# A change to a kernel

A Trainium2 kernel in raw Bass. Each change is traced through the code before it is run; then its result is given, and at the end why.

## The inputs

From the reference program:

~~~python
D_MODEL = 2048
BATCH = 1
SEQ = 256
DEPTH = 2
DEC_BATCH = 1
DEC_SEQ = 64
PAST_LEN = 256
CHUNK = 64
N_A = (DEPTH + 1) // 2
N_C = DEPTH // 2
EPS = 1e-6
RET_HEADS = 8
RET_DK = 128
RET_DV = 128
RET_WIDTH = RET_HEADS * RET_DV
POOL_WINDOWS = (2, 4, 8, 16)
POOL_GROUPS = 4
POOL_WIDTH = D_MODEL // 2
POOL_GROUP_DIM = POOL_WIDTH // POOL_GROUPS
POOL_BUF = max(POOL_WINDOWS) - 1
IN_A = 2 * RET_HEADS * RET_DK + 2 * RET_WIDTH + POOL_WIDTH
ML_HEADS = 8
ML_DK = 128
ML_DV = 256
ML_QK = ML_HEADS * ML_DK
ML_V = ML_HEADS * ML_DV
ML_CONV = 4
IN_C = 2 * ML_QK + 2 * ML_V + 2 * ML_HEADS
D_FF = 5632
FFN_CONV = 3
kernel_name = 'streaming_retention_pool_mlstm_convffn'
_drawn_inputs = setup_inputs
def setup_inputs(seed: int = 0) -> dict:
    key = jax.random.key(seed)
    ks = iter(jax.random.split(key, 40))
    nrm = lambda shape, scale: scale * jax.random.normal(next(ks), shape, jnp.float32)
    return {
        'x_prompt': nrm((BATCH, SEQ, D_MODEL), 1.0),
        'x_sample': nrm((DEC_BATCH, DEC_SEQ, D_MODEL), 1.0),
        'state_ret': nrm((N_A, DEC_BATCH, RET_HEADS, RET_DK, RET_DV), 0.3),
        'cache_pool': nrm((N_A, DEC_BATCH, POOL_BUF, POOL_WIDTH), 1.0),
        'state_mlstm_C': nrm((N_C, DEC_BATCH, ML_HEADS, ML_DK, ML_DV), 0.3),
        'state_mlstm_n': nrm((N_C, DEC_BATCH, ML_HEADS, ML_DK), 0.3),
        'state_mlstm_m': nrm((N_C, DEC_BATCH, ML_HEADS), 1.0),
        'cache_mlstm_conv': nrm((N_C, DEC_BATCH, ML_CONV - 1, 2 * ML_QK), 1.0),
        'cache_ffn_conv': nrm((DEPTH, DEC_BATCH, FFN_CONV - 1, D_FF), 1.0),
        'norm_mix': 1.0 + nrm((DEPTH, D_MODEL), 0.02),
        'norm_ffn': 1.0 + nrm((DEPTH, D_MODEL), 0.02),
        'norm_final': 1.0 + nrm((D_MODEL,), 0.02),
        'w_in_a': nrm((N_A, D_MODEL, IN_A), D_MODEL ** -0.5),
        'w_pool': nrm((N_A, POOL_GROUPS, POOL_GROUP_DIM, POOL_GROUP_DIM), POOL_GROUP_DIM ** -0.5),
        'pool_scale': 1.0 + nrm((N_A, POOL_WIDTH), 0.1),
        'w_out_a': nrm((N_A, RET_WIDTH + POOL_WIDTH, D_MODEL), (RET_WIDTH + POOL_WIDTH) ** -0.5),
        'w_in_c': nrm((N_C, D_MODEL, IN_C), D_MODEL ** -0.5),
        'conv_c_w': nrm((N_C, ML_CONV, 2 * ML_QK), 0.5),
        'conv_c_b': nrm((N_C, 2 * ML_QK), 0.01),
        'b_i': nrm((N_C, ML_HEADS), 0.1),
        'b_f': jnp.linspace(3.0, 6.0, ML_HEADS, dtype=jnp.float32)[None, :] + nrm((N_C, ML_HEADS), 0.1),
        'ml_norm': 1.0 + nrm((N_C, ML_V), 0.02),
        'w_out_c': nrm((N_C, ML_V, D_MODEL), ML_V ** -0.5),
        'w_up': nrm((DEPTH, D_MODEL, D_FF), D_MODEL ** -0.5),
        'w_gate': nrm((DEPTH, D_MODEL, D_FF), D_MODEL ** -0.5),
        'ffn_conv_w': nrm((DEPTH, FFN_CONV, D_FF), 0.6),
        'ffn_conv_b': nrm((DEPTH, D_FF), 0.01),
        'w_down': nrm((DEPTH, D_FF, D_MODEL), D_FF ** -0.5),
    }
def setup_inputs(seed=0):
    import zlib
    import numpy as np
    out = dict(_drawn_inputs(seed))
    spreads = {}
    factors = {'norm_final': 2.91, 'ml_norm': 7.11, 'ffn_conv_b': 7.157}
    for name, (base, spread) in spreads.items():
        noise = np.random.default_rng([zlib.crc32(name.encode()), seed]).standard_normal(out[name].shape)
        drawn = base * np.exp(spread * noise) if base else spread * noise
        out[name] = __import__('jax').numpy.asarray(drawn.astype(out[name].dtype))
    for name, factor in factors.items():
        out[name] = (out[name] * factor).astype(out[name].dtype)
    return out
~~~

## The kernel

This version passes the check below. Parts that the changes do not touch are left out, as marked.

~~~python
from contextlib import ExitStack, contextmanager
import numpy as np
import concourse.bass as bass
from concourse import mybir
F32 = mybir.dt.float32
F32R = mybir.dt.float32r
ALU = mybir.AluOpType
ACT = mybir.ActivationFunctionType
P = 128
D_MODEL, SEQ, DEC_SEQ, PAST_LEN = 2048, 256, 64, 256
T = SEQ + DEC_SEQ
HEADS, DK = 8, 128
RET_DV, ML_DV = 128, 256
POOL_WIDTH, POOL_GROUPS, POOL_BUF = 1024, 4, 15
ML_CONV, FFN_CONV = 4, 3
D_FF, EPS = 5632, 1e-6
KT = D_MODEL // P
FT = D_FF // P
BLOCKS = (16, 16, 12)
RING = 4
UK, UM = 4, 2
UW = UK * UM * P
AHEAD = RING - 1
U_HEADS = 0
# ... lines 25 to 32 left out
UNITS = U_FFN1 + FFN_UNITS
PR_HEADS = 0
PR_POOL = PR_HEADS + HEADS * 2
# ... lines 36 to 38 left out
PR_GATES = PR_FFN0 + FFN_PAIRS
PR_ML = PR_GATES + 1
# ... lines 41 to 43 left out
class Layout:
    def __init__(self):
        self.at, self.width = {}, 0
    def add(self, name, width):
# ... lines 48 to 51 left out
COL = Layout()
# ... lines 53 to 58 left out
CON = Layout()
# ... lines 60 to 63 left out
class Count:
    def __init__(self, sem):
        self.sem, self.base, self.n, self.i, self.per = sem, 0, 0, None, 0
    def inc(self, ins):
        ins.then_inc(self.sem, 1)
        self.n += 1
# ... lines 70 to 84 left out
class Unit:
    def __init__(self, first, i=None, per=0):
        assert per % RING == 0
        self.first, self.i, self.per = first, i, per
        self.slot = first % RING
    def plus(self, k):
        return Unit(self.first + k, self.i, self.per)
    def number(self, add=0):
        return self.first + add if self.i is None else self.i * self.per + (self.first + add)
    def turn(self, scale, add):
        known = self.first // RING * scale + add
        return known if self.i is None else self.i * (self.per // RING * scale) + known
    @property
    def exists(self):
        return self.first < UNITS
def trunk_kernel(nc, x_in, weights, w_pool_in, cols_in, consts_in, ret_tables_in, ret_state_in, ml_state_in,
                 y_out, ret_out, pool_out, c_out, m_out, conv_out, ffn_out):
    with ExitStack() as ctx:
        def sb(name, width, dt=F32, parts=P):
            return ctx.enter_context(nc.sbuf_tensor(name, [parts, width], dt))
        def sem(name):
            return ctx.enter_context(nc.semaphore(name))
        x = sb("x", KT * T)
        a_hi, a_lo = sb("a_hi", KT * T, F32R), sb("a_lo", KT * T, F32R)
        b_hi, b_lo = sb("b_hi", KT * T, F32R), sb("b_lo", KT * T, F32R)
        raw = sb("raw", RING * UW)
        w_hi, w_lo = sb("w_hi", RING * UW, F32R), sb("w_lo", RING * UW, F32R)
        cols = sb("cols", COL.width)
        con = sb("con", CON.width)
        rt = sb("rt", T)
# ... lines 115 to 117 left out
        WORK = 11400
        work = sb("work", WORK)
        used = [0]
        def piece(width, restart=False):
            if restart:
                used[0] = 0
            at = used[0]
            used[0] += width
            assert used[0] <= WORK, used
            return work[:, at:at + width]
        EXT = POOL_BUF + SEQ + POOL_BUF + DEC_SEQ
        SC = SEQ + P + DEC_SEQ
        w_pool = piece(2048, restart=True)
# ... lines 131 to 144 stand in the diff
        pool_a, pool_b = (work[:, heads_only + n * EXT:heads_only + (n + 2) * EXT] for n in (0, 2))
        pooled = piece(2 * T)
        pool_rows = piece(8 * 2 * POOL_BUF)
        QE = 3 + SEQ + 3 + DEC_SEQ
        QW = QE - 3
# ... lines 150 to 175 left out
        def two(ap, width=T):
            return ap.rearrange("p (m t) -> p m t", m=2)
        def tile(ap, t):
            return ap[:, bass.ds(t * T, T)]
        def tiles(ap, t):
            return ap[:, bass.ds(t * T, 2 * T)]
        def col(name, i=0, at=0):
            return cols[:, bass.ds(i + (COL[name] + at), 1)]
        ident, ones = con[:, CON["ident"]:CON["ident"] + P], con[:, CON["ones"]:CON["ones"] + P]
        eps, eps4 = con[:, CON["eps"]:CON["eps"] + 1], con[:, CON["eps4"]:CON["eps4"] + 1]
        late = con[:, CON["late"]:CON["late"] + SEQ]
        gb = ctx.enter_context(nc.psum_tensor("gb", [P, 4, 512], F32))
        ab = ctx.enter_context(nc.psum_tensor("ab", [P, 4, 512], F32))
        def bank(b, m):
            return gb[:, 2 * b + m, 0:T]
        def banks(b):
            return gb[:, 2 * b:2 * b + 2, 0:T]
        def both(ap):
            return ap.unsqueeze(1).to_broadcast([P, 2, T])
# ... lines 195 to 211 stand in the diff
        pooled_ready, pool_summed, pool_hi = sems("pooled_ready pool_summed pool_hi")
        conv_ready, up_ready, f_ready, gelu_ready, up_hi = sems("conv_ready up_ready f_ready gelu_ready up_hi")
        gates_dve, gates_act, gates_turned, gates_tok = sems("gates_dve gates_act gates_turned gates_tok")
        qk_conv, g_masked, late_ready, ml_intra, vm_tok_ready, ml_state, ml_var, ml_y, ml_b_ready, qk_silu = sems(
            "qk_conv g_masked late_ready ml_intra vm_tok_ready ml_state ml_var ml_y ml_b_ready qk_silu")
        m_spread, ml_scores, vm_turned, ml_summed, ml_sq_sum = sems(
            "m_spread ml_scores vm_turned ml_summed ml_sq_sum")
        qk_tanh_ready, em_ready, dw_ready, num_sq_ready, ml_std, o_tanh_ready, ml_y_hi = sems(
            "qk_tanh_ready em_ready dw_ready num_sq_ready ml_std o_tanh_ready ml_y_hi")
        y_ready, = sems("y_ready")
# ... lines 222 to 230 left out
        def _(sp):
            def load(u):
                if u.i is not None or u.first >= RING:
                    sp.wait_ge(lo_ready, u.number(1 - RING))
                sp.dma_start(raw[:, u.slot * UW:(u.slot + 1) * UW],
                             weights[bass.ds(u.number(), 1)].rearrange("o p n -> p (o n)"))\
                    .then_inc(raw_loaded[u.slot], 16)
            def loads(first, count):
                with sp.Fori(0, count // RING) as i:
                    for j in range(RING):
# ... lines 241 to 253 stand in the diff
            for j in range(4, 16):
                load(Unit(j))
            with sp.Fori(1, HEADS) as h:
                for j in range(4):
                    load(Unit(8 + j, h, 8))
                sp.wait_ge(ret_intra, h)
                sp.dma_start(ret_table, head_row(ret_tables_in, h)).then_inc(ret_table_loaded, 16)
                for j in range(4, 8):
                    load(Unit(8 + j, h, 8))
                sp.wait_ge(ret_state, h)
                sp.dma_start(head_row(ret_out, h - 1), s_new).then_inc(ret_stored, 16)
                sp.dma_start(ret_s0, head_row(ret_state_in, h)).then_inc(ret_s0_loaded, 16)
            first = U_HEADS + HEADS * 8 + 8
            loads(first, 8)
            sp.wait_ge(ret_state, HEADS)
            sp.dma_start(ret_out[HEADS - 1], s_new).then_inc(ret_stored, 16)
            loads(first + 8, U_FFN0 + 32 - first - 8)
            sp.wait_ge(b_ready, 2 * HEADS)
            sp.dma_start(pool_out, pool_rows).then_inc(rows_stored, 16)
# ... lines 273 to 275 left out
            sp.dma_start(c_in, ml_state_in[0]).then_inc(c_loaded, 16)
            with sp.Fori(1, HEADS) as h:
                for j in range(12):
                    load(Unit(U_ML + j, h, 12))
                sp.wait_ge(ml_state, h)
                sp.dma_start(head_row(c_out, h - 1), c_new).then_inc(c_stored, 16)
                sp.dma_start(c_in, head_row(ml_state_in, h)).then_inc(c_loaded, 16)
            loads(U_OUTC, 12)
            sp.wait_ge(ml_state, HEADS)
            sp.dma_start(c_out[HEADS - 1], c_new).then_inc(c_stored, 16)
            sp.dma_start(conv_out, conv_rows).then_inc(rows_stored, 16)
            sp.dma_start(m_out, g_m[0:HEADS, 0:2]).then_inc(rows_stored, 16)
            loads(U_OUTC + 12, UNITS - U_OUTC - 12)
            sp.wait_ge(f_ready, FT)
            sp.dma_start(ffn_out, ffn_rows[:]).then_inc(rows_stored, 16)
            for g in range(4):
                sp.wait_ge(y_ready, g + 1)
                sp.dma_start(y_out[:, g * 4 * T:(g + 1) * 4 * T], z[:, g * 4 * T:(g + 1) * 4 * T])\
                    .then_inc(y_stored, 16)
            sp.wait_ge(ret_stored, 16 * HEADS)
            sp.wait_ge(c_stored, 16 * HEADS)
            sp.wait_ge(rows_stored, 16 * 4)
            sp.wait_ge(y_stored, 16 * 4)
        @block.gpsimd
        def _(pool):
            step = Count(pool_step)
            def add_square(t, sem_, at):
                pool.wait_ge(pool_step, step.value())
                pool.wait_ge(sem_, at)
                pool.wait_ge(cols_loaded, 16)
# ... lines 306 to 326 stand in the diff
            squares(4, PR_END - KT // 2, KT // 2 - 1)
        @block.tensor
        def _(pe):
            def unit(u, kg, groups, hi, lo, b, taken=None, outs=UM):
                pe.wait_ge(lo_ready, u.number(1))
                if kg == 0 and taken is not None:
                    pe.wait_ge(pair_taken, taken)
                for m in range(outs):
                    for k in range(UK):
                        at = u.slot * UW + (k * outs + m) * P
                        t = (kg * UK + k) * T
                        for n, (w, v) in enumerate(((w_hi, hi), (w_hi, lo), (w_lo, hi))):
                            last = nc.tensor.matmul(bank(b, m), w[:, at:at + P], v[:, t:t + T],
                                                    start=kg == k == n == 0,
                                                    stop=kg == groups - 1 and k == UK - 1 and n == 2)
# ... lines 342 to 349 stand in the diff
                    last = small(ab[:, 0, 0:T], ones, part, start=n == 0, stop=n == len(parts) - 1)
                last.then_inc(norm_sum, 1)
            def turn(out, src, width, parts=P):
                return nc.tensor.transpose(out, src, ident[0:parts, 0:parts])
            def ret_scores_of(h):
                pe.wait_ge(qk_ready, h + 1)
                for n in range(3):
                    w = P if n < 2 else DEC_SEQ
                    turn(ab[0:w, 0, n * P:(n + 1) * P], k_t[:, n * P:n * P + w], w)
                small(ab[:, 2, 0:SEQ], k_t[:, 0:P], q_t[:, 0:SEQ])
                small(ab[:, 2, SEQ:SEQ + P], k_t[:, P:SEQ], q_t[:, P:SEQ])
                small(ab[0:DEC_SEQ, 2, SEQ + P:SC], k_t[:, SEQ:T], q_t[:, SEQ:T]).then_inc(ret_scores, 1)
            def ret_turn_v(h):
                pe.wait_ge(pair_taken, h * 2 + 2)
                for n in range(3):
                    w = P if n < 2 else DEC_SEQ
                    last = turn(ab[0:w, 1, n * P:(n + 1) * P], v_t[:, n * P:n * P + w], w)
                last.then_inc(v_turned, 1)
            def ret_sums(h):
                pe.wait_ge(v_tok_ready, h + 1)
                pe.wait_ge(ret_intra, h + 1)
                pe.wait_ge(ret_s0_loaded, h * 16 + 16)
                small(ab[:, 3, 0:SEQ], v_tok[:, 0:P], s_t[:, 0:SEQ], stop=False)
                small(ab[:, 3, P:SEQ], v_tok[:, P:2 * P], s_t[:, SEQ:SEQ + P], start=False)
                small(ab[:, 3, SEQ:T], v_tok[0:DEC_SEQ, 2 * P:3 * P], s_t[0:DEC_SEQ, SEQ + P:SC], stop=False)
                small(ab[:, 3, SEQ:T], ret_s0, q_dec, start=False)
                small(ab[:, 0, 0:P], k_tok[:, 0:P], v_tok[:, 0:P], stop=False)
                small(ab[:, 0, 0:P], k_tok[:, P:2 * P], v_tok[:, P:2 * P], start=False)
                small(ab[:, 0, P:2 * P], k_tok[0:DEC_SEQ, 2 * P:3 * P], v_tok[0:DEC_SEQ, 2 * P:3 * P])\
                    .then_inc(ret_summed, 1)
            def ret_square_sum(h):
                pe.wait_ge(ret_sq, h + 1)
                small(ab[:, 1, 0:T], ones, o_sq).then_inc(ret_sq_sum, 1)
            def pool_product(j):
                pe.wait_ge(pooled_ready, j + 1)
                pe.wait_ge(b_ready, HEADS + 2 * j)
                for m in range(2):
                    for c in range(2):
                        at = (2 * (POOL_GROUPS - 1 - j) + c) * 2 * P + m * P
                        last = small(ab[:, 2 + m, 0:T], w_pool[:, at:at + P], pooled[:, c * T:(c + 1) * T],
                                     start=c == 0, stop=c == 1)
                last.then_inc(pool_summed, 1)
            def ret_tail(h, j):
                if j == 1:
                    ret_turn_v(h)
                if j == 2:
# ... lines 396 to 421 stand in the diff
                    j = 4 * p + kg
                    unit(Unit(U_POOL + j), kg, 4, a_hi, a_lo, p % 2, PR_POOL + p - 1)
                    ret_tail(HEADS - 1, j)
                    if j in (7, 10, 14):
# ... lines 426 to 491 left out
            def ml_turn_v(h):
                pe.wait_ge(pair_taken, h * 3 + (PR_ML + 2))
                pe.wait_ge(em_ready, h * 2 + 2)
                for e in range(2):
                    for n in range(3):
# ... lines 497 to 499 left out
                        last = turn(out, vm_t[:, e * T + n * P:e * T + n * P + w], w)
# ... lines 501 to 525 left out
            def ml_head(h, i):
                for j in range(12):
                    q, kg = divmod(j, 4)
                    u = Unit(U_ML + j) if i is None else Unit(U_ML + 12 + j, i, 12)
                    taken = PR_ML + q - (q > 0) if i is None else i * 3 + (PR_ML + 3 + q - (q > 0))
                    if i is None and q == 0:
                        taken = PR_GATES
# ... lines 533 to 535 left out
                    if i is None and j == 5:
                        pe.wait_ge(gates_act, 4)
                        for n in range(3):
                            w = P if n < 2 else DEC_SEQ
                            last = turn(ab[0:w, 3, n * 64:(n + 1) * 64], g_pair[0:64, n * P:n * P + w], w, 64)
# ... lines 541 to 560 left out
        def _(act):
            def split(u):
                if not u.exists:
                    return
                act.wait_ge(raw_loaded[u.slot], u.turn(16, 16))
                if u.i is not None or u.first >= RING:
                    act.wait_ge(unit_used, u.number(1 - RING))
                at = u.slot * UW
# ... lines 569 to 575 stand in the diff
                last.then_inc(a_hi_ready, 1)
            def norm(k):
# ... lines 578 to 624 stand in the diff
                if j in (8, 11, 15):
                    pool_upper((8, 11, 15).index(j))
            def out_pairs(unit0, pair0, weight, extra):
                for kg in range(4):
                    split(Unit(unit0 + AHEAD + kg))
                    extra(kg)
                with act.Fori(0, KT // UM - 1) as i:
# ... lines 632 to 642 left out
            def ffn_upper(g, t):
                act.wait_ge(up_ready, g + 1)
                act.wait_ge(cols_loaded, 16)
                nc.scalar.activation(tiles(b_hi, t), up, ACT.Copy).then_inc(up_hi, 1)
            def z_of(p):
                for m in range(2):
                    last = nc.scalar.activation(tile(z, p * 2 + m), tile(x, p * 2 + m), ACT.Copy,
                                                scale=col("final", p * 2, m))
                last.then_inc(z_ready, 1)
# ... lines 652 to 695 left out
            def gates(j):
# ... lines 697 to 702 left out
                if j == 2:
                    act.wait_ge(gates_dve, 3)
                    nc.scalar.activation(g_rows[H8, T:2 * T], g_e[H8, :], ACT.Exp, scale=-1.0)
                    nc.scalar.activation(g_rows[H8, 2 * T:2 * T + 1], cols[H8, COL["m0"]:COL["m0"] + 1], ACT.Exp,
                                         bias=g_m[H8, 3:4]).then_inc(gates_act, 1)
                    nc.scalar.activation(g_pair[32:32 + HEADS, 0:SEQ], g_pair[H8, 0:SEQ], ACT.Exp,
                                         bias=g_m[H8, 2:3])
                    nc.scalar.activation(g_pair[32:32 + HEADS, SEQ:T], g_pair[H8, SEQ:T], ACT.Exp,
                                         bias=g_m[H8, 3:4]).then_inc(gates_act, 1)
# ... lines 712 to 719 left out
            def ml_steps(h, j, first=False):
# ... lines 721 to 723 left out
                if j == (6 if not first else 7):
# ... lines 725 to 731 left out
                    nc.scalar.activation(dw[0:DEC_SEQ, SEQ + P:SC], late_x[0:DEC_SEQ, SEQ + P:SC], ACT.Exp,
                                         scale=-1.0).then_inc(dw_ready, 1)
# ... lines 734 to 758 left out
        def _(dve):
            step = Count(dve_step)
            V = nc.vector
            def own():
                dve.wait_ge(dve_step, step.value())
            def split(u):
                if not u.exists:
                    return
                dve.wait_ge(hi_ready, u.number(1))
                at = u.slot * UW
                V.tensor_tensor(w_lo[:, at:at + UW], raw[:, at:at + UW], w_hi[:, at:at + UW].bitcast(F32),
                                ALU.subtract).then_inc(lo_ready, 1)
            def a_lower(p, weight, ready):
                dve.wait_ge(a_hi_ready, ready)
                for m in range(2):
                    t = p * 2 + m
                    last = V.scalar_tensor_tensor(tile(a_lo, t), tile(x, t), col(weight, p * 2, m),
                                                  tile(a_hi, t).bitcast(F32), ALU.mult, ALU.subtract)
                last.then_inc(a_ready, 1)
            def norm(k):
                dve.wait_ge(norm_std, k + 1)
                V.reciprocal(rt[:], std[:]).then_inc(rt_ready, 1)
                dve.wait_ge(rt_ready, k + 1)
            def used(u_last):
                dve.wait_ge(unit_used, u_last)
            def add_to_x(p, b, units, taken):
                used(units)
                V.tensor_tensor(two(tiles(x, p * 2)), banks(b), two(tiles(x, p * 2)), ALU.add)\
# ... lines 787 to 803 stand in the diff
                s = ab[:, 2, :]
                V.tensor_tensor(s_t[:, 0:SEQ], s[:, 0:SEQ], ret_table[:, 0:SEQ], ALU.mult)
                V.tensor_tensor(s_t[:, SEQ:SEQ + P], s[:, SEQ:SEQ + P], ret_table[:, 0:P], ALU.mult)
                V.tensor_tensor(s_t[0:DEC_SEQ, SEQ + P:SC], s[0:DEC_SEQ, SEQ + P:SC],
                                ret_table[0:DEC_SEQ, 0:DEC_SEQ], ALU.mult)
                for n in range(3):
                    w = P if n < 2 else DEC_SEQ
                    V.tensor_scalar(k_tok[0:w, n * P:(n + 1) * P], ab[0:w, 0, n * P:(n + 1) * P],
                                    con[0:w, bass.ds(h + (CON["kdec"] + n * HEADS), 1)], None, ALU.mult)
                V.tensor_tensor(q_dec, q_t[:, SEQ:T], ret_table[:, SEQ:RET_TABLE], ALU.mult).then_inc(ret_intra, 1)
            def ret_tail(h, j, stored=True):
                if j == 0:
                    used(h * 8 + 8)
                    V.tensor_tensor(v_t, bank(1, 0), rt[:], ALU.mult)
                    V.tensor_tensor(z_g, bank(1, 1), rt[:], ALU.mult).then_inc(pair_taken, 1)
                if j == 2:
                    dve.wait_ge(gate_tanh, h + 1)
                    dve.wait_ge(pair_taken, h * 2 + 2)
                    V.scalar_tensor_tensor(gate, tanh_g, 1.0, z_g, ALU.add, ALU.mult)
                    dve.wait_ge(v_turned, h + 1)
                    V.tensor_copy(v_tok[:, 0:2 * P], ab[:, 1, 0:2 * P])
                    V.tensor_copy(v_tok[0:DEC_SEQ, 2 * P:3 * P], ab[0:DEC_SEQ, 1, 2 * P:3 * P])\
                        .then_inc(v_tok_ready, 1)
                if j == 3:
                    dve.wait_ge(ret_summed, h + 1)
                    if stored:
                        dve.wait_ge(ret_stored, h * 16)
                    V.tensor_copy(s_new[:, 0:RET_DV], ab[:, 0, 0:P])
                    V.scalar_tensor_tensor(s_new[:, RET_DV:2 * RET_DV], ret_s0,
                                           con[:, bass.ds(h + CON["gamma_l"], 1)], ab[:, 0, P:2 * P],
                                           ALU.mult, ALU.add).then_inc(ret_state, 1)
                if j == 6:
                    dve.wait_ge(v_tok_ready, h + 1)
                    dve.wait_ge(ret_std, h + 1)
                    step.inc(V.tensor_tensor(mix, mix, gate, ALU.mult))
                    step.inc(V.reciprocal(o_rs, o_std))
                    own()
                    V.tensor_tensor(mix, mix, o_rs, ALU.mult).then_inc(mix_ready, 1)
                if j == 7:
                    dve.wait_ge(mix_ready, h + 1)
                    dve.wait_ge(mix_hi, h + 1)
                    V.tensor_tensor(tile(b_lo, h), mix, tile(b_hi, h).bitcast(F32), ALU.subtract)\
                        .then_inc(b_ready, 1)
            def pool_steps(j, units):
# ... lines 848 to 850 left out
                taken, b = PR_POOL + j + 1, j % 2
                j = POOL_GROUPS - 1 - j
                ext, dst, other = two(pool_ext, EXT), two(pool_a, EXT), two(pool_b, EXT)
# ... lines 854 to 860 left out
                V.tensor_tensor(ext[:, :, s0:EXT], src[:, :, SEQ:T], both(rt[:])[:, :, SEQ:T], ALU.mult)\
                    .then_inc(pair_taken, 1)
                dve.wait_ge(pair_taken, taken)
# ... lines 864 to 868 left out
                for level in range(j + 1):
# ... lines 870 to 874 left out
                    src, dst, other = dst, other, dst
# ... lines 876 to 880 left out
                own()
                V.scalar_tensor_tensor(two(pooled)[:, :, 0:SEQ], src[:, :, p0:p0 + SEQ], 1.0 / w,
                                       ext[:, :, POOL_BUF:POOL_BUF + SEQ], ALU.mult, ALU.subtract)
                V.scalar_tensor_tensor(two(pooled)[:, :, SEQ:T], src[:, :, d0:d0 + DEC_SEQ], 1.0 / w,
                                       ext[:, :, s0:EXT], ALU.mult, ALU.subtract).then_inc(pooled_ready, 1)
            def pool_lower(j):
                dve.wait_ge(pool_hi, j + 1)
                for m in range(2):
# ... lines 889 to 935 stand in the diff
                    split(Unit(16 + AHEAD + j, i, 8))
                    ret_tail(i + 1, j)
                    if j == 4:
                        ret_qk(i + 2, i * 8 + 20)
                    if j == 7:
                        ret_weigh(i + 2)
            for j in range(16):
                split(Unit(U_POOL + AHEAD + j))
# ... lines 944 to 973 left out
            def ffn_conv(layer, t, g, units, taken):
# ... lines 975 to 985 left out
                for n in range(FFN_CONV):
                    for m in range(2):
# ... lines 988 to 991 left out
                        else:
                            if m == 0:
                                own()
                            ins = V.scalar_tensor_tensor(conv[:, m, :], ext[:, m, n:n + GW], w, conv[:, m, :],
# ... lines 996 to 1125 left out
            def ml_qk(h, units):
# ... lines 1127 to 1136 left out
                for n in range(ML_CONV):
                    for m in range(2):
# ... lines 1139 to 1142 left out
                        else:
                            if m == 0:
                                own()
                            ins = V.scalar_tensor_tensor(z[:, m, :], ext[:, m, n:n + QW], w, z[:, m, :],
# ... lines 1147 to 1207 left out
            def ml_tail(h, j):
                if j == 0:
# ... lines 1210 to 1212 left out
                    for m in range(2):
                        last = V.scalar_tensor_tensor(h_n[:, m * T:(m + 1) * T], ab[:, m, 0:T],
# ... lines 1215 to 1286 left out
def shape_constants():
# ... lines 1288 to 1292 left out
    con = np.zeros((P, CON.width), np.float32)
# ... lines 1294 to 1317 left out
def units_of(w):
    k, m = w.shape
    return w.reshape(k // (UK * P), UK, P, m // (UM * P), UM * P).transpose(3, 0, 2, 1, 4).reshape(-1, P, UW)
def kernel(**inputs):
    import concourse.bacc as bacc
    from concourse.bass_utils import run_bass_kernel_spmd
    a = {k: np.asarray(v) for k, v in inputs.items()}
    weights = np.zeros((UNITS, P, UW), np.float32)
# ... lines 1326 to 1331 stand in the diff
    weights[U_OUTA:U_FFN0] = units_of(np.concatenate([w[:HEADS * RET_DV], turned]))
    w = a["w_in_c"][0]
    qk_w = w[:, :2 * HEADS * DK].reshape(D_MODEL, 2, HEADS, DK).transpose(0, 2, 1, 3).reshape(D_MODEL, HEADS, 2 * DK)
    v_w = w[:, 2048:4096].reshape(D_MODEL, HEADS, ML_DV)
    o_w = w[:, 4096:6144].reshape(D_MODEL, HEADS, ML_DV)
    weights[U_ML:U_OUTC] = units_of(np.stack([qk_w, v_w, o_w], 2).reshape(D_MODEL, -1))
    g_w = w[:, 6144:].reshape(KT // UK, UK, P, 2, HEADS).transpose(0, 2, 1, 3, 4)
    gate_units = weights[U_GATES:U_ML, :, :UK * P].reshape(4, P, UK, 4, 32)
# ... lines 1340 to 1362 left out
    cols = np.zeros((P, COL.width), np.float32)
# ... lines 1364 to 1383 left out
    con, tables = shape_constants()
# ... lines 1385 to 1412 left out
~~~

## The check

Each version is built for the chip and then run in the instruction-level simulator with its race detector on. The run must end, and the outputs must be finite and agree with the reference within bounds. A version can fail by a data race, a semaphore race, a deadlock, NaN or inf, wrong values, a read of memory that it has not written, or a refusal by the build. The simulator fills memory that was never written with NaN and refuses most reads of bytes that still belong to an earlier tile. The race detector takes semaphore waits and drains, with what follows from them, as order. Queue order serves between TensorE's matmuls and transposes, except in the row-tile case below; on another engine it does not order a compute instruction's write after an earlier compute instruction's read, whatever the distance. It also counts as data races, when nothing orders them, two engines on one PSUM bank and 32-partition quadrant, reads included; two matmuls from different row tiles of one tiling mode into one bank and quadrant; and two Pool instructions in which different Q7 cores both read or both write the same 16 partitions, the cores being counted from each operand's start partition. A wait on an engine's compute instruction covers its earlier compute instructions. Most reads of SBUF or PSUM bytes last written under another tensor's name are refused, padding included.

## Change 1, to the kernel above

~~~diff
--- before.py
+++ after.py
@@ -131,14 +131,13 @@
         sin_r = piece(T)
         ret_table, ret_s0 = piece(RET_TABLE), piece(RET_DV)
         heads_only = used[0]
+        first_sq = work[:, heads_only + 5 * T:heads_only + 5 * T + 16 * T]
         q_t, k_t, q_swap, k_swap, cos_r = (piece(T) for _ in range(5))
         v_t, z_g, tanh_g, gate = (piece(T) for _ in range(4))
         k_tok, v_tok = piece(3 * P), piece(3 * P)
         s_t = piece(SC)
         q_dec = piece(DEC_SEQ)
         s_new = piece(2 * RET_DV)
-        sq_pair = work[:, used[0]:used[0] + 2 * T]
-        sq_half = work[:, used[0] + 2 * T:used[0] + 3 * T]
         o_sq, o_std, o_rs, mix = (piece(T) for _ in range(4))
         pool_ext = piece(2 * EXT)
         assert 5 * T >= 4 * EXT
@@ -195,17 +194,17 @@
         def sems(text):
             return [sem(name) for name in text.split()]
         raw_loaded = [sem(f"raw_loaded{s}") for s in range(RING)]
-        x_loaded = [sem(f"x_loaded{n}") for n in range(4)]
-        cols_loaded, con_loaded, w_pool_loaded, ret_table_loaded, ret_s0_loaded, c_loaded = sems(
-            "cols_loaded con_loaded w_pool_loaded ret_table_loaded ret_s0_loaded c_loaded")
+        x_loaded = [sem(f"x_loaded{n}") for n in range(5)]
+        mix_loaded, cols_loaded, con_loaded, w_pool_loaded, ret_table_loaded, ret_s0_loaded, c_loaded = sems(
+            "mix_loaded cols_loaded con_loaded w_pool_loaded ret_table_loaded ret_s0_loaded c_loaded")
         ret_stored, c_stored, y_stored, rows_stored = sems("ret_stored c_stored y_stored rows_stored")
         hi_ready, lo_ready, unit_used, pair_taken = sems("hi_ready lo_ready unit_used pair_taken")
         a_hi_ready, a_ready, sq_done, pool_step = sems("a_hi_ready a_ready sq_done pool_step")
         norm_sum, norm_std, rt_ready = sems("norm_sum norm_std rt_ready")
-        dve_squares, last_squares, z_ready = sems("dve_squares last_squares z_ready")
+        first_squares, first_sum, last_squares, z_ready = sems("first_squares first_sum last_squares z_ready")
         dve_step, = sems("dve_step")
-        qk_ready, ret_intra, v_tok_ready, ret_state, mix_ready = sems(
-            "qk_ready ret_intra v_tok_ready ret_state mix_ready")
+        qk_raw, qk_ready, ret_intra, v_tok_ready, ret_state, mix_ready = sems(
+            "qk_raw qk_ready ret_intra v_tok_ready ret_state mix_ready")
         ret_scores, v_turned, ret_summed, ret_sq_sum = sems("ret_scores v_turned ret_summed ret_sq_sum")
         gate_tanh, ret_sq, ret_std, mix_hi = sems("gate_tanh ret_sq ret_std mix_hi")
         b_ready, = sems("b_ready")
@@ -241,13 +240,21 @@
                         load(Unit(first + j, i, RING))
             def head_row(array, h):
                 return array[bass.ds(h, 1)].rearrange("o p n -> p (o n)")
-            for n in range(4):
-                q = slice(n * 4 * T, (n + 1) * 4 * T)
+            def load_x(n, first, count):
+                q = slice(first * T, (first + count) * T)
                 sp.dma_start(x[:, q], x_in[:, q]).then_inc(x_loaded[n], 16)
-                if n == 0:
-                    sp.dma_start(cols[:], cols_in).then_inc(cols_loaded, 16)
-                load(Unit(n))
+            sp.dma_start(cols[:, 0:KT], cols_in[:, 0:KT]).then_inc(mix_loaded, 16)
+            load_x(0, 0, 2)
+            load(Unit(0))
+            load_x(1, 2, 2)
+            load(Unit(1))
+            load_x(2, 4, 4)
+            load(Unit(2))
+            load(Unit(3))
+            load_x(3, 8, 4)
+            load_x(4, 12, 4)
             sp.dma_start(con[:], consts_in).then_inc(con_loaded, 16)
+            sp.dma_start(cols[:, KT:], cols_in[:, KT:]).then_inc(cols_loaded, 16)
             sp.dma_start(ret_table, ret_tables_in[0]).then_inc(ret_table_loaded, 16)
             sp.dma_start(ret_s0, ret_state_in[0]).then_inc(ret_s0_loaded, 16)
             sp.dma_start(w_pool, w_pool_in).then_inc(w_pool_loaded, 16)
@@ -306,21 +313,15 @@
                 step.inc(nc.gpsimd.tensor_tensor(sq_one[:], tile(x, t), tile(x, t), ALU.mult))
                 pool.wait_ge(pool_step, step.value())
                 step.inc(nc.gpsimd.tensor_tensor(sq_sum[:], sq_sum[:], sq_one[:], ALU.add))
-            def squares(norm, pair, pairs=KT // 2, loaded=False):
-                if norm:
+            def squares(norm, pair, pairs=KT // 2):
+                if norm > 1:
                     pool.wait_ge(norm_sum, norm)
                 step.inc(nc.gpsimd.memset(sq_sum[:], 0.0))
                 with counted(pool, pairs, [(step, 4)]) as i:
                     for m in range(2):
-                        if loaded:
-                            add_square(i * 2 + m, cols_loaded, 16)
-                        else:
-                            add_square(i * 2 + m, pair_taken, i + (pair + 1))
+                        add_square(i * 2 + m, pair_taken, i + (pair + 1))
                 pool.wait_ge(pool_step, step.value())
                 nc.gpsimd.tensor_copy(sq_one[:, 0:1], sq_sum[:, 0:1]).then_inc(sq_done, 1)
-            pool.wait_ge(x_loaded[0], 16)
-            pool.wait_ge(x_loaded[1], 16)
-            squares(0, 0, KT // 4, loaded=True)
             squares(1, PR_OUTA)
             squares(2, PR_GATES - KT // 2)
             squares(3, PR_OUTC)
@@ -342,8 +343,12 @@
                 last.then_inc(unit_used, 1)
             def small(out, lhs, rhs, start=True, stop=True):
                 return nc.tensor.matmul(out, lhs, rhs, start=start, stop=stop)
+            def first_norm():
+                pe.wait_ge(con_loaded, 16)
+                pe.wait_ge(first_sum, 1)
+                small(ab[:, 0, 0:T], ones, first_sq[:, 0:T]).then_inc(norm_sum, 1)
             def norm(k, more=((con_loaded, 16),)):
-                pe.wait_ge(sq_done, k + 1)
+                pe.wait_ge(sq_done, k)
                 pe.wait_ge(*more[0])
                 parts = [sq_sum[:], *more[1:]]
                 for n, part in enumerate(parts):
@@ -396,26 +401,33 @@
                     ret_sums(h)
                 if j == 4:
                     ret_square_sum(h)
-            def head(h, i, tail):
+            def head(h, i):
                 for j in range(8):
                     q, kg = divmod(j, 4)
-                    if kg == 0 and i is None:
-                        taken = None
-                    elif kg == 0:
-                        taken = i * 2 + (q + 1)
-                    if i is None and kg == j:
-                        pe.wait_ge(a_ready, 2 * kg + 2)
-                    unit(Unit(j) if i is None else Unit(8 + j, i, 8), kg, 4, a_hi, a_lo, q,
-                         taken if kg == 0 else None)
-                    if i is None and j == 2:
-                        norm(0, ((dve_squares, 1), sq_half))
-                    if tail:
-                        ret_tail(h - 1, j)
+                    unit(Unit(16 + j, i, 8), kg, 4, a_hi, a_lo, q, i * 2 + (q + 3))
+                    ret_tail(h - 1, j)
                     if j == 6:
                         ret_scores_of(h)
-            head(0, None, False)
-            with pe.Fori(0, HEADS - 1) as i:
-                head(i + 1, i, True)
+            for kg in range(4):
+                pe.wait_ge(a_ready, 2 * kg + 2)
+                unit(Unit(2 * kg), kg, 4, a_hi, a_lo, 0)
+                unit(Unit(2 * kg + 1), kg, 4, a_hi, a_lo, 1)
+            for j in range(8):
+                q, kg = divmod(j, 4)
+                unit(Unit(8 + j), kg, 4, a_hi, a_lo, q, q + 1)
+                if j == 0:
+                    first_norm()
+                if j == 2:
+                    ret_scores_of(0)
+                    ret_turn_v(0)
+                if j == 4:
+                    ret_sums(0)
+                if j == 5:
+                    ret_square_sum(0)
+                if j == 7:
+                    ret_scores_of(1)
+            with pe.Fori(0, HEADS - 2) as i:
+                head(i + 2, i)
             pe.wait_ge(w_pool_loaded, 16)
             for p in range(POOL_GROUPS):
                 for kg in range(4):
@@ -569,7 +581,7 @@
                 nc.scalar.activation(w_hi[:, at:at + UW], raw[:, at:at + UW], ACT.Copy).then_inc(hi_ready, 1)
             def a_upper(p, weight, sem_, at):
                 act.wait_ge(sem_, at)
-                act.wait_ge(cols_loaded, 16)
+                act.wait_ge(mix_loaded if weight == "mix0" else cols_loaded, 16)
                 for m in range(2):
                     last = nc.scalar.activation(tile(a_hi, p * 2 + m), tile(x, p * 2 + m), ACT.Copy,
                                                 scale=col(weight, p * 2, m))
@@ -578,47 +590,63 @@
                 act.wait_ge(norm_sum, k + 1)
                 nc.scalar.activation(std[:], ab[:, 0, 0:T], ACT.Sqrt, scale=1.0 / D_MODEL, bias=eps)\
                     .then_inc(norm_std, 1)
+            def ret_gate(h):
+                act.wait_ge(pair_taken, h * 2 + 2)
+                nc.scalar.activation(tanh_g, z_g, ACT.Tanh, scale=0.5).then_inc(gate_tanh, 1)
+            def ret_squares(h):
+                act.wait_ge(ret_summed, h + 1)
+                nc.scalar.activation(mix, ab[:, 3, 0:T], ACT.Copy)
+                nc.scalar.activation(o_sq, ab[:, 3, 0:T], ACT.Square).then_inc(ret_sq, 1)
+            def ret_std_of(h):
+                act.wait_ge(ret_sq_sum, h + 1)
+                nc.scalar.activation(o_std, ab[:, 1, 0:T], ACT.Sqrt, scale=4.0 / RET_DV, bias=eps4)\
+                    .then_inc(ret_std, 1)
+            def ret_mix(h):
+                act.wait_ge(mix_ready, h + 1)
+                act.wait_ge(cols_loaded, 16)
+                nc.scalar.activation(tile(b_hi, h), mix, ACT.Copy).then_inc(mix_hi, 1)
             def ret_tail(h, j):
                 if j == 1:
-                    act.wait_ge(pair_taken, h * 2 + 2)
-                    nc.scalar.activation(tanh_g, z_g, ACT.Tanh, scale=0.5).then_inc(gate_tanh, 1)
+                    ret_gate(h)
                 if j == 4:
-                    act.wait_ge(ret_summed, h + 1)
-                    nc.scalar.activation(mix, ab[:, 3, 0:T], ACT.Copy)
-                    nc.scalar.activation(o_sq, ab[:, 3, 0:T], ACT.Square).then_inc(ret_sq, 1)
+                    ret_squares(h)
                 if j == 5:
-                    act.wait_ge(ret_sq_sum, h + 1)
-                    nc.scalar.activation(o_std, ab[:, 1, 0:T], ACT.Sqrt, scale=4.0 / RET_DV, bias=eps4)\
-                        .then_inc(ret_std, 1)
+                    ret_std_of(h)
                 if j == 7:
-                    act.wait_ge(mix_ready, h + 1)
-                    act.wait_ge(cols_loaded, 16)
-                    nc.scalar.activation(tile(b_hi, h), mix, ACT.Copy).then_inc(mix_hi, 1)
+                    ret_mix(h)
             def pool_upper(j):
                 act.wait_ge(pool_summed, j + 1)
                 for m in range(2):
                     last = nc.scalar.activation(tile(b_hi, HEADS + 2 * j + m), ab[:, 2 + m, 0:T], ACT.Copy,
                                                 scale=col("pool_scale", 0, 2 * (POOL_GROUPS - 1 - j) + m))
                 last.then_inc(pool_hi, 1)
-            act.wait_ge(cols_loaded, 16)
-            for s in range(AHEAD):
-                if s == 0:
-                    split(Unit(s))
-                for p in range(2):
-                    a_upper(2 * s + p, "mix0", x_loaded[s], 16)
-                if s:
-                    split(Unit(s))
-            a_upper(6, "mix0", x_loaded[3], 16)
-            a_upper(7, "mix0", x_loaded[3], 16)
+            nc.scalar.preload_act_table(ACT.Sqrt)
+            for q in range(4):
+                a_upper(2 * q, "mix0", x_loaded[q + 1 if q else 0], 16)
+                split(Unit(2 * q))
+                a_upper(2 * q + 1, "mix0", x_loaded[q + 1], 16)
+                split(Unit(2 * q + 1))
+                nc.scalar.activation(first_sq[:, q * 4 * T:(q + 1) * 4 * T], x[:, q * 4 * T:(q + 1) * 4 * T],
+                                     ACT.Square).then_inc(first_squares, 1)
+            for u in range(8, 8 + AHEAD):
+                split(Unit(u))
             for j in range(8):
-                split(Unit(AHEAD + j))
-                if j == 2:
+                split(Unit(8 + AHEAD + j))
+                if j == 0:
                     act.wait_ge(con_loaded, 16)
                     norm(0)
-            with act.Fori(0, HEADS - 1) as i:
+                if j == 2:
+                    ret_gate(0)
+                if j == 5:
+                    ret_squares(0)
+                if j == 6:
+                    ret_std_of(0)
+                if j == 7:
+                    ret_mix(0)
+            with act.Fori(0, HEADS - 2) as i:
                 for j in range(8):
-                    split(Unit(8 + AHEAD + j, i, 8))
-                    ret_tail(i, j)
+                    split(Unit(16 + AHEAD + j, i, 8))
+                    ret_tail(i + 1, j)
             for j in range(16):
                 split(Unit(U_POOL + AHEAD + j))
                 ret_tail(HEADS - 1, j)
@@ -787,17 +815,28 @@
                     .then_inc(pair_taken, 1)
                 dve.wait_ge(pair_taken, taken)
             half = slice(0, P // 2), slice(P // 2, P)
-            def ret_qk(h, units):
+            def ret_rotated(h, units, cos, sin):
                 used(units)
                 for dst, swap, m in ((q_t, q_swap, 0), (k_t, k_swap, 1)):
-                    V.tensor_tensor(dst, bank(0, m), cos_r, ALU.mult)
-                    V.tensor_tensor(swap[half[0], :], bank(0, m)[half[1], :], sin_r[half[1], :], ALU.mult)
-                    last = V.tensor_tensor(swap[half[1], :], bank(0, m)[half[0], :], sin_r[half[0], :], ALU.mult)
+                    V.tensor_tensor(dst, bank(0, m), cos, ALU.mult)
+                    V.tensor_tensor(swap[half[0], :], bank(0, m)[half[1], :], sin[half[1], :], ALU.mult)
+                    last = V.tensor_tensor(swap[half[1], :], bank(0, m)[half[0], :], sin[half[0], :], ALU.mult)
                 last.then_inc(pair_taken, 1)
                 dve.wait_ge(pair_taken, h * 2 + 1)
+            def ret_qk(h, units):
+                ret_rotated(h, units, cos_r, sin_r)
                 V.tensor_tensor(q_t, q_t, q_swap, ALU.add)
                 V.tensor_tensor(k_t, k_t, k_swap, ALU.add).then_inc(qk_ready, 1)
                 dve.wait_ge(qk_ready, h + 1)
+            def first_qk():
+                ret_rotated(0, 7, con[:, CON["cos"]:CON["cos"] + T], con[:, CON["sin"]:CON["sin"] + T])
+                V.tensor_tensor(q_t, q_t, q_swap, ALU.add)
+                V.tensor_tensor(k_t, k_t, k_swap, ALU.add).then_inc(qk_raw, 1)
+            def first_qk_scaled():
+                dve.wait_ge(qk_raw, 1)
+                V.tensor_tensor(q_t, q_t, rt[:], ALU.mult)
+                V.tensor_tensor(k_t, k_t, rt[:], ALU.mult).then_inc(qk_ready, 1)
+                dve.wait_ge(qk_ready, 1)
             def ret_weigh(h):
                 dve.wait_ge(ret_table_loaded, h * 16 + 16)
                 dve.wait_ge(ret_scores, h + 1)
@@ -889,47 +928,48 @@
                     t = HEADS + 2 * j + m
                     V.scalar_tensor_tensor(tile(b_lo, t), ab[:, 2 + m, 0:T], col("pool_scale", 0, 2 * (POOL_GROUPS - 1 - j) + m),
                                            tile(b_hi, t).bitcast(F32), ALU.mult, ALU.subtract).then_inc(b_ready, 1)
-            dve.wait_ge(cols_loaded, 16)
-            for s in range(AHEAD):
-                dve.wait_ge(x_loaded[s], 16)
-                if s == 0:
-                    split(Unit(s))
-                for p in range(2):
-                    a_lower(2 * s + p, "mix0", 2 * s + p + 1)
-                if s:
-                    split(Unit(s))
-            dve.wait_ge(x_loaded[3], 16)
-            a_lower(6, "mix0", 7)
-            a_lower(7, "mix0", 8)
-            V.memset(two(pool_ext, EXT)[:, :, 0:POOL_BUF], 0.0)
+            dve.wait_ge(mix_loaded, 16)
+            for q in range(4):
+                a_lower(2 * q, "mix0", 2 * q + 1)
+                split(Unit(2 * q))
+                a_lower(2 * q + 1, "mix0", 2 * q + 2)
+                split(Unit(2 * q + 1))
+            split(Unit(8))
+            dve.wait_ge(first_squares, 4)
+            w = 8 * T
+            step.inc(V.tensor_tensor(first_sq[:, 0:w], first_sq[:, 0:w], first_sq[:, w:2 * w], ALU.add))
+            own()
+            split(Unit(9))
             dve.wait_ge(con_loaded, 16)
+            first_qk()
+            for w in (4 * T, 2 * T):
+                step.inc(V.tensor_tensor(first_sq[:, 0:w], first_sq[:, 0:w], first_sq[:, w:2 * w], ALU.add))
+                own()
+            V.tensor_tensor(first_sq[:, 0:T], first_sq[:, 0:T], first_sq[:, T:2 * T], ALU.add).then_inc(first_sum, 1)
+            split(Unit(10))
             for j in range(8):
-                split(Unit(AHEAD + j))
+                split(Unit(8 + AHEAD + j))
                 if j == 0:
-                    other = work[:, heads_only:heads_only + 2 * T]
-                    for p in range(4, 8):
-                        dst = sq_pair if p == 4 else other
-                        step.inc(V.tensor_tensor(dst, tiles(x, 2 * p), tiles(x, 2 * p), ALU.mult))
-                        own()
-                        if p > 4:
-                            step.inc(V.tensor_tensor(sq_pair, sq_pair, other, ALU.add))
-                            own()
-                    V.tensor_tensor(sq_half, sq_pair[:, 0:T], sq_pair[:, T:2 * T], ALU.add).then_inc(dve_squares, 1)
-                if j == 3:
                     norm(0)
+                    V.memset(two(pool_ext, EXT)[:, :, 0:POOL_BUF], 0.0)
+                    first_qk_scaled()
                     V.tensor_tensor(cos_r, con[:, CON["cos"]:CON["cos"] + T], rt[:], ALU.mult)
                     step.inc(V.tensor_tensor(sin_r, con[:, CON["sin"]:CON["sin"] + T], rt[:], ALU.mult))
+                if j == 1:
+                    ret_tail(0, 0)
+                if j == 2:
+                    ret_weigh(0)
+                if j == 3:
+                    ret_tail(0, 2)
                 if j == 4:
+                    ret_tail(0, 3, stored=False)
+                if j == 5:
                     own()
-                    ret_qk(0, 4)
+                    ret_qk(1, 12)
+                if j == 6:
+                    ret_tail(0, 6)
                 if j == 7:
-                    ret_weigh(0)
-            for j in range(8):
-                split(Unit(8 + AHEAD + j))
-                ret_tail(0, j, stored=False)
-                if j == 4:
-                    ret_qk(1, 12)
-                if j == 7:
+                    ret_tail(0, 7)
                     ret_weigh(1)
             with counted(dve, HEADS - 2, [(step, 2)]) as i:
                 for j in range(8):
@@ -1326,6 +1366,7 @@
     w = a["w_in_a"][0]
     parts = w[:, :4 * HEADS * DK].reshape(D_MODEL, 4, HEADS, DK).transpose(0, 2, 1, 3).reshape(D_MODEL, -1)
     weights[U_HEADS:U_POOL] = units_of(parts)
+    weights[0:8] = weights[0:8].reshape(2, 4, P, UW).transpose(1, 0, 2, 3).reshape(8, P, UW)
     weights[U_POOL:U_OUTA] = units_of(w[:, 4 * HEADS * DK:]).reshape(POOL_GROUPS, 4, P, UW)[::-1].reshape(-1, P, UW)
     w = a["w_out_a"][0]
     turned = w[HEADS * RET_DV:].reshape(POOL_GROUPS, -1, D_MODEL)[::-1].reshape(-1, D_MODEL)
~~~

### Trace

1. Hunks in order.
 - Layout: `first_sq` becomes a view of `work`; `sq_pair` and `sq_half` go.
 - Semaphores: five `x_loaded`, plus `mix_loaded`, `first_squares`, `first_sum`, `qk_raw`; `dve_squares` goes.
 - SP: `cols` is loaded in two parts, `x` in five, and units 0 to 3 are interleaved.
 - Pool: `squares(0)` goes.
 - PE: `first_norm`; `norm` waits `sq_done` k; units 0 to 7 alternate gb pairs 0 and 1; head 1 is unrolled with head 0's tail; the loop is shortened to HEADS-2.
 - ACT: tail pieces become functions; a table preload and squares of x are added; the prologue is rebuilt.
 - DVE: `ret_rotated`, `first_qk`, `first_qk_scaled`; the prologue is rebuilt.
 - Host: `weights[0:8]` is permuted.

2. Space. `q_dec` is DEC_SEQ wide and equals `ret_table[:, SEQ:RET_TABLE]`, so RET_TABLE = 320. `heads_only` = 2048+320+320+128 = 2816. `first_sq` is 4416..9536, under 11400. It starts after `cos_r` (ending 4416) and covers `v_t` 4416, `z_g` 4736, `tanh_g`, `gate`, `k_tok`, `v_tok`, `s_t`, `q_dec`, `s_new`, `o_sq`..`mix` (to 8512), `pool_ext` (8512..9212) and part of `pooled`. `q_t`..`k_swap`, which `first_qk` writes while the sums live, lie outside it.

3. Loads. x tiles per semaphore: 0-1, 2-3, 4-7, 8-11, 12-15. ACT at q=0 waits `x_loaded[0]`, then `[1]`, then squares tiles 0-3; at q=1 it waits `[2]`; at q=3, `[4]`. Each square reads loaded bytes. DVE `a_lower` reads x without its own wait, but `a_hi_ready` follows ACT's wait. Closed.

4. `cols`: `a_upper` for `mix0` and DVE now wait only `mix_loaded`, which covers columns 0..KT-1. The placement of `mix0` in COL is in a left-out line; nothing printed contradicts column 0. Does a later DVE column read lack `cols_loaded`? ACT waits it in `ret_mix(0)` before `mix_hi`, and DVE waits `mix_hi` 1 in `ret_tail(0, 7)`, before any `pool_scale` read. ACT itself is covered too.

5. Weight order. Units were q*4+kg; `reshape(2, 4,...).transpose(1, 0, 2, 3)` gives 2kg+q, and the final reshape copies, so no aliasing occurs. PE runs Unit(2kg) into pair 0 and Unit(2kg+1) into pair 1, numbers 0..7 in order. Four groups are open at once, but each `gb[:, 2*b+m]` is a whole 2 KiB bank, so, by the Trainium skill's PSUM page, one start flag clears only its own bank. `a_ready` 2kg+2 matches pairs 2kg and 2kg+1.

6. Ring, units 0 to 10. ACT `split(4)` waits `unit_used` 1; PE unit 0 needs `a_ready` 2 and `lo_ready` 1, given by DVE `a_lower(0)`, `split(0)`, `a_lower(1)`. `split(6)` waits 3; unit 2 needs `a_ready` 4. `split(10)` waits 7; unit 6 needs `a_ready` 8. SP's `load(Unit(4))` waits `lo_ready` 1, after unconditional loads. DVE splits 0..7, 8, 9, 10 in order, so `lo_ready` counts hold.

7. Sum. DVE waits `first_squares` 4, adds 8T, `own()`, then after `first_qk` adds 4T and 2T with `own()` after each, and the last T add increments `first_sum`. 16 tiles fold to one. PE `first_norm` waits `con_loaded` and `first_sum`, and reads `first_sq[:, 0:T]` in F32 against F32 `ones`.

8. `first_qk`: `used(7)` means units 0..6, so pair 0 is finished; unit 7 may write pair 1 at the same time, in other banks. `pair_taken` 1 follows, and unit 8 waits 1 before overwriting pair 0. The adds wait `pair_taken` 1; the scaled products wait `qk_raw` 1 and come after `rt_ready`. (q·cos + swap)·rt equals the old product with scaled tables, since `rt` is the same on every partition.

9. Reuse of `first_sq`. Does the DVE write of `v_t` race with PE's read? `norm(0)` waits `norm_std`, after ACT's wait on `norm_sum`, after the matmul. `z_g` overlays T..2T, which the last DVE add reads; that add's `first_sum` precedes the same chain, so the same-engine write-after-read has a semaphore path. `tanh_g` on ACT waits `pair_taken` 2. `pool_ext` at offset 4096 sits in the half read by the 8T add, and `own()` precedes its memset. `k_tok` and `s_t` overlay bytes read by adds that were also waited for. `mix` and `o_sq`, written by ACT, follow through `ret_summed`.

10. Head 0's tail, all engines.
 - DVE j=0: split 11, norm, `qk_ready` 1. PE after unit 8 does the norm; after unit 10, scores (`qk_ready` 1) and `ret_turn_v(0)` (`pair_taken` 2, from DVE j=1, after split 12). ACT `split(12)` needs `unit_used` 9, unit 8: met.
 - DVE j=2 `ret_weigh(0)` needs scores; j=3 needs `gate_tanh` (ACT j=2) and `v_turned`. ACT `split(15)` needs `unit_used` 12: unit 11 has `lo_ready` 12 from DVE j=0.
 - PE unit 12 takes 2, then `ret_sums(0)` needs `v_tok_ready` and `ret_intra`, from j=3 and j=2. DVE j=4 needs `ret_summed`. ACT j=5: `split(16)` needs `unit_used` 13, met before `ret_sums`; its `raw` comes from SP at h=1, `lo_ready` 13.
 - PE unit 13, then `ret_sq`; ACT j=6 std, `split(17)` needs 14; DVE j=6 needs `ret_std`; ACT j=7 `split(18)` needs unit 14, then `mix_ready`; DVE j=7 `mix_hi`. PE unit 15 then scores of head 1, with `qk_ready` 2 from DVE j=5.
 No cycle.

11. ab banks. Scores(0) overwrite bank 0 read by ACT's std: `qk_ready` follows `norm_std`. `ret_sums(0)` overwrites bank 0 after `ret_intra`. Square sums overwrite bank 1 after `v_tok_ready`. Scores(1) overwrite banks 0 and 2 after `qk_ready` 2, later on DVE than `ret_tail(0, 3)` and `ret_weigh(0)`. `ret_qk(1)` overwrites `q_t`, read by `q_dec`: DVE waited `ret_summed`, behind `ret_intra`. Its `cos_r` and `sin_r` reads follow `own()`.

12. Loops. PE: Unit(16+j, i, 8), heads 2..7, units 16..63; taken is 3, 4 at i=0 and 13, 14 at i=5, matching `ret_qk` and V takes of the head before. ACT splits 19 onward, `ret_tail(i + 1)`; DVE loop is unchanged. Table for head 1 needs `ret_intra` 1 and is waited as 32.

13. Pool: the first `squares(1)` has no earlier reader of `sq_sum`, so skipping the `norm_sum` wait is sound; x reads wait `pair_taken`. `sq_done` reaches 1..4 for norms 1..4, matching `norm`'s new k. `squares(2)` still waits `norm_sum` 2, since `first_norm` gives the first.

14. Legality: ACT Square and Copy on SBUF F32 are ordinary. `preload_act_table` is a builder call whose body is not printed; the Trainium skill does not say how it is spelled, and no printed line shows it refused.

15. Forecast: no fault is found. The riskiest new access is `v_t`, `z_g` and `pool_ext` written over `first_sq`; `dve.wait_ge(norm_std, k + 1)` closes the first two and `own()` after the 8T add the third. Remaining doubt rests on the unseen COL order and the preload call. A pass is expected.

Verdict before the run: it passes the check (chance of passing: 88 in 100).

### Result

The version passed the check. It also gave the right result on a Trainium2 chip.

## Why change 1 passed

A near version failed with a data race:

~~~text
RaceCondition: Single-core race (core 0)
WRITE(work) without proper synchronization with prior op WRITE(work) which is Activation instruction #28, but this WRITE is only synchronized with Activation instructions through #27.
Prior Instruction I-8498 : ACT Activation out=[dt.float32@work_set+8256:[[11400, 128], [1, 1280]]] in=[dt.float32@x_set+3840:[[5120, 128], [1, 1280]], 0, 1, 0] func=ActivationFunctionType.Square  update:S[first_squares]++1
Current Instruction I-10117 : DVE Memset out=[dt.float32@work_set+8512:[[11400, 128], [350, 2], [1, 15]]] mode=Const constant=0 
~~~

From that version to this one:

~~~diff
--- before.py
+++ after.py
@@ -935,5 +935,4 @@
                 a_lower(2 * q + 1, "mix0", 2 * q + 2)
                 split(Unit(2 * q + 1))
-            V.memset(two(pool_ext, EXT)[:, :, 0:POOL_BUF], 0.0)
             split(Unit(8))
             dve.wait_ge(first_squares, 4)
@@ -953,4 +952,5 @@
                 if j == 0:
                     norm(0)
+                    V.memset(two(pool_ext, EXT)[:, :, 0:POOL_BUF], 0.0)
                     first_qk_scaled()
                     V.tensor_tensor(cos_r, con[:, CON["cos"]:CON["cos"] + T], rt[:], ALU.mult)
~~~

The change lays `first_sq` over later buffers of `work`. It starts at 4416, so the Square for q = 3 writes 8256 to 9536. `pool_ext` starts at 8512, and its memset writes 15 columns there and 15 more at 8862, inside that range.

In the passing version the memset stands after `norm(0)`. By then DVE has passed `dve.wait_ge(first_squares, 4)`, which orders all four Squares before it. It has also passed the 8T add, which reads 2560 to 5120 of `first_sq`, with `own()` after it. The memset falls at offset 4096 there, so the old bytes are written and read before they are zeroed.

The near version put the memset before `split(Unit(8))`, ahead of that wait. DVE's latest wait on ACT was then `hi_ready` 8 in `split(Unit(7))`. With seven activations per q, that is #27, and the Square after it is #28. The message names this pair: I-8498, the Square at `work_set+8256`, and I-10117, the memset at `work_set+8512`.

The rule comes from the message and the stated check: a write by another engine needs a semaphore wait that covers it. The near version on a chip is not run.

The trace in hindsight. Step 9 decided it: it placed `pool_ext` "at offset 4096", in the half read by the 8T add, and closed it with `own()`. Step 7 had quoted the wait on `first_squares` 4, which orders the ACT Square of the near message before that add.

Step 4 rested on the unprinted place of `mix0` in COL, and step 14 on the unprinted body of `preload_act_table`. The pass, in the check and on the chip, settles both for this version. Step 2 inferred RET_TABLE = 320 from the `q_dec` slice; the message's `work_set+8256`, which is 4416 + 3840, confirms the resulting start.

To carry over. When a change lays a scratch buffer over later buffers, check every early initialisation of those buffers, memsets included, against the waits that cover the scratch's last writer on another engine and its last reader.
